# A change to a kernel

A Trainium2 kernel in Tile. Each change is traced through the code before it is run; then its result is given, and at the end why.

## The inputs

From the reference program:

~~~python
D_MODEL = 1024
BATCH = 1
SEQ = 1024
DEPTH = 1
DEC_BATCH = 8
DEC_SEQ = 1
PAST_LEN = 1024
PAGE_SIZE = 128
HEAD_DIM = 64
N_HEADS_A = D_MODEL // 128
N_KV_A = N_HEADS_A // 4
GROUP_A = N_HEADS_A // N_KV_A
CMP_BLK = 32
CMP_STRIDE = 16
SLC_BLK = 64
N_SEL = 16
WINDOW = 512
Q_BLOCK = 128
C_CONV = D_MODEL // 2
CONV_W = 31
N_MEM = 256
N_HEADS_M = 4
D_FF = ((8 * D_MODEL // 3 + 127) // 128) * 128
FFN_CONV_W = 3
ROPE_THETA = 500000.0
ROPE_DIM = HEAD_DIM // 4
EPS = 1e-6
BIG = 1e9
N_ROW_COMP = 4
Q_A_COLS = N_HEADS_A * HEAD_DIM
KV_A_COLS = 3 * 2 * N_KV_A * HEAD_DIM
GATE_A_COLS = 3 * N_HEADS_A
GLU_COLS = 2 * C_CONV
Q_M_COLS = N_HEADS_M * HEAD_DIM
MERGE_COLS = 3 * D_MODEL
IN_COLS = Q_A_COLS + KV_A_COLS + GATE_A_COLS + GLU_COLS + Q_M_COLS + MERGE_COLS
kernel_name = 'nsa_conformer_memory_hybrid_step'
~~~

The reference program's inputs, by name, type and shape:

~~~text
x_prompt: float32 [1, 1024, 1024]
x_sample: float32 [8, 1, 1024]
cache_nsa: float32 [1, 80, 128, 4, 2, 64]
cache_win: float32 [1, 8, 512, 2, 2, 64]
cache_conv: float32 [1, 8, 30, 512]
cache_ffn: float32 [1, 8, 2, 2816]
cache_mem: float32 [1, 8, 256, 2, 4, 64]
page_table: int32 [8, 8]
mem_prompt: float32 [1, 256, 1024]
norm_attn: float32 [1, 1024]
w_in: float32 [1, 1024, 5656]
q_norm: float32 [1, 64]
k_norm: float32 [1, 3, 64]
cmp_pe: float32 [1, 2, 32, 64]
w_cmp: float32 [1, 2, 32, 64, 64]
w_o_nsa: float32 [1, 512, 1024]
conv_w: float32 [1, 31, 512]
conv_b: float32 [1, 512]
conv_ln_g: float32 [1, 512]
conv_ln_b: float32 [1, 512]
w_o_conv: float32 [1, 512, 1024]
norm_mem: float32 [1, 1024]
w_mem_kv: float32 [1, 1024, 512]
mq_norm: float32 [1, 64]
mk_norm: float32 [1, 64]
w_o_mem: float32 [1, 256, 1024]
w_out: float32 [1, 1024, 1024]
norm_ffn: float32 [1, 1024]
w_ffn_up: float32 [1, 1024, 5632]
ffn_conv_w: float32 [1, 3, 2816]
ffn_conv_b: float32 [1, 2816]
w_ffn_down: float32 [1, 2816, 1024]
~~~

## The kernel

This version passes the check below. Parts that the changes do not touch are left out, as marked.

~~~python
import math
from contextlib import ExitStack
import concourse.bass as bass
import concourse.tile as tile
from concourse import mybir
F = mybir.dt.float32
R = mybir.dt.float32r
I32 = mybir.dt.int32
AF = mybir.ActivationFunctionType
OP = mybir.AluOpType
AX = mybir.AxisListType
PSUM = bass.MemoryType.PSUM
DRAM = bass.MemoryType.DRAM
T = 1032
TS = 1024
NB = 8
TW = 344
TH = 516
TP_ = 258
EPS = 1e-6
BIGM = 1e30
TINY = 1.17549435e-38
ROPE_SHUF = [(i + 8) % 16 if i < 16 else i for i in range(32)]
VEC = {}
# ... lines 25 to 29 left out
NVEC = _off
W_Q, W_KV, W_A, W_B, W_QM, W_GM = 0, 4, 10, 14, 18, 20
# ... lines 32 to 35 left out
class Plan:
    LAT = {("PE", "ACT"): 200, ("PE", "DVE"): 290, ("ACT", "DVE"): 150, ("ACT", "PE"): 280, ("DVE", "PE"): 260,
           ("DVE", "ACT"): 180, ("POOL", "PE"): 240, ("ACT", "ACT"): 150, ("DVE", "DVE"): 125, ("POOL", "POOL"): 100,
           ("PE", "PE"): 0}
    def __init__(self):
        self.on, self.opt, self.prio, self.count = False, False, None, 0
        self.acc, self.new, self.wait, self.free, self.done = {}, [], {}, {}, []
    @staticmethod
    def is_ap(x):
        return hasattr(x, "tensor") and hasattr(x, "ap")
    def box(self, x):
        t, ap, off = x.tensor, x.ap, x.offset
        if bass.MemoryType.DRAM in str(x.space):
            return t.name, (0, 1, off, off + 1 + sum((n - 1) * abs(s) for s, n in ap)), None
        if t.name not in self.at:
            return t.name, (0, 128, 0, 512), None
        s0 = ap[0][0]
        start, end = self.at[t.name]
        p, f = off // s0, start + off % s0
        return "sbuf", (p, p + ap[0][1], f, f + 1 + sum((n - 1) * abs(s) for s, n in ap[1:])), (start, end, t.name)
    def touch(self, o, name, box, tile, write):
        t = tile if tile else (box[2], box[3], name)
        for part in range(t[0] // 512, (t[1] - 1) // 512 + 1):
            l = self.acc.setdefault((name, part), [])
            for b, q, w, u in l:
                if (write or w) and q is not o:
                    if u[2] == t[2]:
                        hit = b[0] < box[1] and box[0] < b[1] and b[2] < box[3] and box[2] < b[3]
                    else:
                        hit = u[0] < t[1] and t[0] < u[1]
                    if hit:
                        o.deps[q] = o.deps.get(q, False) or (w and not write)
            if write:
                l[:] = [e for e in l if not (box[0] <= e[0][0] and e[0][1] <= box[1] and
                                             (box[2] <= e[3][0] and e[3][1] <= box[3] if e[3][2] != t[2] else
                                              box[2] <= e[0][2] and e[0][3] <= box[3]))]
            l.append((box, o, write, t))
    def record(self, eng, method, f, a, k):
# ... lines 74 to 90 left out
        if eng == "PE":
            self.touch(o, "group " + a[0].tensor.name, (0, 1, 0, 1), None, k.get("start", True))
        if method == "activation" and a[2] not in (AF.Copy, AF.Square):
            self.touch(o, "table", (0, 1, 0, 1), None, False)
        o.ns, o.lat = self.cost(eng, method, a, k, outs, ins)
# ... lines 96 to 98 left out
    def record_any(self, forms):
        o, outs, ins = self.record(*forms[0])
        o.alts = {}
        for eng, method, f, a, k in forms:
            o.alts[eng] = ((lambda f=f, a=a, k=k: f(*a, **k)),) + self.cost(eng, method, a, k, outs, ins)
    def table(self, eng, fn):
        o = Op()
        o.eng, o.fn, o.n, o.opt, o.prio, o.deps, o.ns, o.lat, o.alts = eng, fn, self.count, False, self.count, {}, 1300.0, 0, None
        self.count += 1
        self.touch(o, "table", (0, 1, 0, 1), None, True)
        self.new.append(o)
    @staticmethod
    def cost(eng, method, a, k, outs, ins):
        def size(x):
            return math.prod(x.shape[1:])
        n = max([size(x) for x in outs + ins if Plan.is_ap(x) and bass.MemoryType.DRAM not in str(x.space)] or [0])
        psum = any(bass.MemoryType.PSUM in str(x.space) for x in ins)
        aps = sum(1 for x in ins if size(x) == 1 and n > 1)
        if "dma" in method:
            x = outs[0]
# ... lines 119 to 125 left out
        if eng == "POOL":
            return (2.1 * n + 150.0 if method == "tensor_tensor" else 0.8333 * n + 161.0 + 83.0 * aps), 0
        two = method in ("tensor_copy", "tensor_scalar", "memset") and not psum
        return (0.52 if two else 1.0417) * n + 69.0 + 61.0 * aps, 0
    def flush(self):
# ... lines 131 to 163 left out
    def enter(self, o):
        o.ready = {e: max([self.after(q, e, raw) for q, raw in o.deps.items()] or [0.0]) for e in (o.alts or (o.eng,))}
        for e in o.ready:
            self.wait.setdefault(e, []).append(o)
    def first(self, e, o):
        end = max(self.free.get(e, 0.0), o.ready[e]) + o.alts[e][1]
        for x in o.alts:
            if x != e:
                t = max(self.free.get(x, 0.0), o.ready[x])
                t += sum(q.alts[x][1] if q.alts else q.ns for q in self.wait[x]
                         if q is not o and (q.prio, q.n) < (o.prio, o.n) and q.ready[x] <= t)
                if t + o.alts[x][1] < end:
                    return False
        return True
    def after(self, q, e, raw):
        if q.eng == e and not raw:
            return q.end
        return q.end + q.lat + self.LAT.get((q.eng, e), 200)
class Engine:
    def __init__(self, plan, name, eng):
        self._p, self._n, self._e = plan, name, eng
    def __getattr__(self, method):
        f = getattr(self._e, method)
        if not self._p.on:
            return f
        return lambda *a, **k: self._p.record(self._n, method, f, a, k)
class Arena:
    def __init__(self, nc, words, table):
        self.nc, self.table, self.live, self.count, self.at, self.twin = nc, table, {}, 0, {}, {}
        self.base = -(-nc.sbuf_base // 32) * 32
        nc.alloc_sbuf_tensor("slab", [128, words], F)
    def tensor(self, name, shape, dtype, word):
        self.count += 1
        x = self.nc.alloc_sbuf_tensor_at(f"{name}_{self.count}", list(shape), dtype, offset=self.base + 4 * word).ap()
        self.at[x.tensor.name] = (word, word + math.prod(shape[1:]))
        return x
    def plain(self, x):
        if x.tensor.name not in self.twin:
            self.twin[x.tensor.name] = self.tensor("plain", x.shape, F, self.at[x.tensor.name][0])
        return self.twin[x.tensor.name]
class Scope:
    def __init__(self, arena, name):
        self.arena, self.name, self.tiles, self.turn = arena, name, {}, {}
        self.at, self.end = arena.table[name]
        self.start = self.at
        for n, x in arena.live.items():
            assert self.end <= x.start or x.end <= self.start, (name, n)
        arena.live[name] = self
    def tile(self, shape, dtype, name, bufs=1):
        l = self.tiles.setdefault(name, [])
        i = self.turn.get(name, -1) + 1
        self.turn[name] = i
        if i < bufs:
            n = math.prod(shape[1:])
            s = self.at
            self.at += -(-n // 8) * 8
            assert self.at <= self.end, (self.name, self.at - self.start)
            x = self.arena.tensor(name, shape, dtype, s)
            l.append(x)
        return l[i % min(bufs, len(l))]
    def close(self):
        del self.arena.live[self.name]
class Banks:
    def __init__(self, pool):
        self.all = [pool.tile([128, 512], F, name=f"bank{i}") for i in range(8)]
        self.turn = {}
    def use(self, **names):
        self.names = {k: [self.all[i] for i in v] for k, v in names.items()}
    def __call__(self, name):
        i = self.turn.get(name, -1) + 1
        self.turn[name] = i
        return self.names[name][i % len(self.names[name])]
def drain(g):
    for _ in g:
        pass
def body(tc, d):
    nc = tc.nc
    top = ExitStack()
    with top:
        pass
        _body(tc, nc, d, top)
GM0, GM1 = 0, 19
E0, LL = ('a', 'vp'), 'pp'
GQ = 'a'
VH, VL = 'p', 'v'
KB, PB, SB, HB, JB, LA = 2, 2, 3, 3, 2, 2
TP, VP = 2, 1
BK, BQ = 'av', 'aav'
PF = (0, 4, 1)
PW, OB = 2, 2
SK = 1
MB = 3
W4, PG, PFB, QL, KL, PHB = ("p", "p"), "a", 2, "v", "v", 4
WORDS = 53200
_REL = {"bp": (25344, 2072), "vm": (24320, 1024), "gp": (13080, 6768), "gp2": (0, 7928), "ap": (19848, 4472), "mp": (0, 8320),
        "x0": (0, 12680), "kcp": (20296, 2304), "kc": (0, 19488), "dq": (22600, 2744), "kd": (9712, 10584), "ke": (0, 21312),
        "q4": (0, 27400), "e1": (0, 20640), "ep": (20640, 3784), "gp5": (20640, 3784)}
LAY = {"cp": (0, 1496), "rp": (1496, 6616), "rw": (6616, 8152), "fs": (6616, 8152), "xb": (28792, 37048), "xt": (8152, 24664),
# ... lines 262 to 267 left out
FP, GSB, OTB, CVP = 0.0, 3, 4, 8e5
AH, BP = 2.5, 4.0
SLK = {'PE': 30.0, 'ACT': 60.0, 'DVE': 60.0, 'POOL': 60.0, 'SP': 60.0}
GP = (2, 5, 8, 11, 14, 17, 20)
HE, LE, UPL, DNL = "ap", "vp", 3, 8
ORD = (7, 6, 5, 4, 3, 2, 1, 0)
RB, RW, TB, VB, KH = 3, 3, 2, 2, 'p'
def _body(tc, nc, d, top):
    dp = top.enter_context(tc.tile_pool(name="dp", bufs=1, space=DRAM))
# ... lines 277 to 279 left out
    bank = Banks(top.enter_context(tc.tile_pool(name="psum", bufs=1, space=PSUM)))
# ... lines 281 to 284 left out
    ET = mybir.EngineType
    MANUAL = {ET.PE, ET.Activation, ET.DVE, ET.Pool}
    plan.on = True
    def table(name):
        plan.table("ACT", lambda: tc.keep_in_program_order(nc.scalar.preload_act_table_set(name)))
    def hi(e, out, in_, scale=None):
        if e == "a":
            act.activation(out, in_, AF.Copy, scale=1.0 if scale is None else scale)
        elif e == "p":
            pool.tensor_scalar(out, in_, 1.0 if scale is None else scale, 0.0, op0=OP.mult, op1=OP.add)
        elif scale is None:
            vec.tensor_copy(out, in_)
        else:
            vec.tensor_scalar(out, in_, scale, None, op0=OP.mult)
    def lo(e, out, in_, h):
        (vec if e == "v" else pool).tensor_tensor(out, in_, h.bitcast(F), op=OP.subtract)
    def either(*forms):
        plan.record_any([(e._n, m, getattr(e._e, m), a, k) for e, m, a, k in forms])
    def hi_(out, in_, engines="ap"):
        f = {"a": (act, "activation", (out, in_, AF.Copy), dict(scale=1.0)),
             "p": (pool, "tensor_scalar", (out, in_, 1.0, 0.0), dict(op0=OP.mult, op1=OP.add)),
             "v": (vec, "tensor_copy", (out, in_), {})}
        either(*[f[e] for e in engines])
    def two_(out, x, y, op, engines="vp"):
        either(*[({"v": vec, "p": pool}[e], "tensor_tensor", (out, x, y), dict(op=op)) for e in engines])
    def lo_(out, in_, h, engines="vp"):
        two_(out, in_, h.bitcast(F), OP.subtract, engines)
    def split_(h, l, x):
        hi_(h, x, HE)
        lo_(l, x, h, LE)
    def halves2(z, x, f):
        act.activation(z, f, AF.Copy, scale=V("hs"))
        vec.scalar_tensor_tensor(x, f, V("hm"), z.bitcast(F), OP.mult, OP.add)
    ident = cp.tile([128, 128], F, name="ident")
    vt = cp.tile([128, NVEC], F, name="vt")
    ones_f = cp.tile([128, 128], F, name="ones_f")
    bd_f = cp.tile([128, 128], F, name="bd_f")
    ones = cp.tile([128, 128], R, name="ones")
    bd = cp.tile([128, 128], R, name="bd")
# ... lines 324 to 329 left out
    def V(n, i=0):
        return vt[:, VEC[n] + i:VEC[n] + i + 1]
    specs = []
    def add_chunk(ap, n):
        ids = []
        for k0 in range(0, n, 4):
            m = min(4, n - k0)
            ids.append((len(specs), k0, m))
            specs.append((ap[:, k0:k0 + m], m))
        return ids
    LEAD = 3
    ws = {"dma": 0, "split": 0, "engines": E0, "lead": LEAD}
    wt_tiles, w_tiles = {}, {}
    def w_dma(i):
        ap, n = specs[i]
        t = rw.tile([128, 4, 128], F, name="wt", bufs=3)
        keep = plan.prio
        if plan.opt:
            plan.prio = ws.get("prio", 5e5)
        sp.dma_start(t[:, :n], ap)
        plan.prio = keep
        wt_tiles[i] = t
    def w_split(i):
# ... lines 353 to 357 left out
        h = rp.tile([128, 4, 128], R, name="wh", bufs=5)
        l = rp.tile([128, 4, 128], R, name="wl", bufs=5)
# ... lines 360 to 364 left out
    def w_get(i):
        while ws["split"] < min(i + ws["lead"], len(specs)):
            while ws["dma"] < min(ws["split"] + 3, len(specs)):
                w_dma(ws["dma"])
                ws["dma"] += 1
            w_split(ws["split"])
            ws["split"] += 1
        while ws["dma"] < min(ws["split"] + 3, len(specs)):
            w_dma(ws["dma"])
            ws["dma"] += 1
        assert ws["split"] - i <= 5
        return w_tiles[i]
    def mm3(ps, wh, wl, xh, xl, start, stop, **k):
        pe.matmul(ps, wh, xh, start=start, stop=False, **k)
        pe.matmul(ps, wh, xl, start=False, stop=False, **k)
        pe.matmul(ps, wl, xh, start=False, stop=stop, **k)
# ... lines 381 to 397 left out
    def rstd(ss, c, y0, ty, n):
        p = ss.shape[0]
        act.activation(y0, ss, AF.Ln, scale=c, bias=EPS)
        act.activation(y0, y0, AF.Exp, scale=-0.5)
        vec.scalar_tensor_tensor(ty, ss, EPS / c, y0, OP.add, OP.mult)
        vec.scalar_tensor_tensor(ty, ty, -0.5 * c, y0, OP.mult, OP.mult)
        vec.scalar_tensor_tensor(ty, ty, 1.5, y0, OP.add, OP.mult)
    hpool, ap_, xp_ = Scope(arena, "hpool"), Scope(arena, "ap"), Scope(arena, "x0")
    H = [(hpool.tile([128, 8, TW], R, name=f"hh{t}"), hpool.tile([128, 8, TW], R, name=f"hl{t}")) for t in range(3)]
    smp = hpool.tile([128, 10, NB], F, name="smp")
    qD = dp.tile([4, 128, T], F, name="qD")
    kvD = dp.tile([6, 128, T], F, name="kvD")
    qmD = dp.tile([2, 128, T], F, name="qmD")
    kmD = dp.tile([2, 128, 256], F, name="kmD")
    cnD = dp.tile([4, 128, T], F, name="cnD")
    omD = dp.tile([2, 128, T], F, name="omD")
    gaD = dp.tile([24, T], F, name="gaD")
    gmD = dp.tile([24, 128, T], F, name="gmD")
    xD = dp.tile([2, 8, 128, TH], F, name="xD")
    gD = dp.tile([22, 128, T], F, name="gD")
# ... lines 418 to 421 left out
    def src(n):
        s = n.rstrip("0123456789")
        m = int(n[len(s):])
        if s == "mem":
            return d.wmem[m]
        return d.w_in[{"a": W_A, "b": W_B, "qm": W_QM, "q": W_Q, "kv": W_KV, "gm": W_GM}[s] + m]
# ... lines 428 to 431 left out
    mh = xp_.tile([128, 8, 256], R, name="mh")
    ml = xp_.tile([128, 8, 256], R, name="ml")
    nrm = xp_.tile([128, 12, 3], F, name="nrm")
# ... lines 435 to 437 left out
    def load_n(t):
        x = xp_.tile([128, 3, 1024], F, name="xn", bufs=2)
        for i, (o, n) in enumerate(tiles[:3 if t < 3 else 2]):
            sp.dma_start(x[:n, i], d.xN[t * TW + o:t * TW + o + n] if t < 3 else d.memN[o:o + n])
        xns[t] = x
# ... lines 443 to 450 left out
    def head_norm1(z, n, dim=128):
        sq = ap_.tile([128, TW], F, name="sq", bufs=3)
        sh = ap_.tile([128, TW], R, name="sqh", bufs=3)
        sl = ap_.tile([128, TW], R, name="sql", bufs=3)
        act.activation(sq[:dim, :n], z, AF.Square)
        hi("p", sh[:dim, :n], sq[:dim, :n])
        lo("p", sl[:dim, :n], sq[:dim, :n], sh[:dim, :n])
        return sh, sl
    def head_norm2(z, n, shl, gain, out, dim=128):
        ss = bank("nn")
        pe.matmul(ss[:dim, :n], bd[:dim, :dim], shl[0][:dim, :n], start=True, stop=False)
        pe.matmul(ss[:dim, :n], bd[:dim, :dim], shl[1][:dim, :n], start=False, stop=True)
        y0 = ap_.tile([128, TW], F, name="y0", bufs=2)
        ty = ap_.tile([128, TW], F, name="ty", bufs=2)
        rstd(ss[:dim, :n], 1.0 / 64, y0[:dim, :n], ty[:dim, :n], n)
        vec.scalar_tensor_tensor(out, z, gain, ty[:dim, :n], OP.mult, OP.mult)
    def norm_in(t, gain, hh, hl):
# ... lines 468 to 470 left out
        for i, (o, n) in enumerate(ts):
            junk = xp_.tile([128, 1024], F, name="junk")
# ... lines 473 to 491 left out
    omT = bp.tile([128, 2, T], F, name="omT")
    vm = Scope(arena, "vm")
    VM = vm.tile([128, 2, 4, 128], R, name="VM")
    def memory():
        for m in range(4):
            ps = bank("pj")
            drain(unit(chunks["mem%d" % m], ps[:, :256], lambda k: (mh[:, k], ml[:, k]), range(8)))
            z = xp_.tile([128, TW], F, name="zm", bufs=4)
# ... lines 500 to 515 left out
    G = gp.tile([128, 4, 30 + T], F, name="G")
    CV = [gp.tile([128, T], F, name="CV")] + [G[:, c, 30:30 + T] for c in range(3)]
    cst = gp.tile([128, 4, NB, 31], F, name="cst")
    cstp = [gp.tile([128, NB, 31], F, name=f"cstp{i}") for i in range(2)]
# ... lines 520 to 534 left out
    def tok(t):
        return slice(t * TW, (t + 1) * TW)
    cfs = {}
    def cf(n):
        if n not in cfs:
            cfs[n] = gp2.tile([128, T], F, name="cf", bufs=2)
        return cfs[n]
    qg = cp.tile([128, 2], F, name="qg")
# ... lines 543 to 545 left out
    def post(n, t, ps):
# ... lines 547 to 551 left out
        if s == "b":
            sg = gp2.tile([128, TW], F, name="zS", bufs=4)
# ... lines 554 to 560 left out
        if s in ("q", "qm") or n in ("kv2", "kv4"):
            z = gp2.tile([128, TW], F, name="zS", bufs=4)
# ... lines 563 to 565 left out
            def second():
# ... lines 567 to 569 left out
                else:
                    head_norm2(z, TW, shl, gain, z)
                    sw = gp2.tile([128, TW], F, name="sw", bufs=2)
# ... lines 573 to 591 left out
            def second():
                if m in (3, 5):
                    vec.tensor_copy(smp[:, 6 if m == 3 else 7], o[:, TS:T])
                    sp.dma_start(kvD[1 if m == 3 else 3], o)
                    sp.dma_start(d.o_rows[3] if m == 3 else d.o_win[1], o)
                else:
                    sp.dma_start(d.o_rows[m], o)
                    sp.dma_start(kvD[4 + m], o)
            return second
        if s == "gm":
            o = hpool.tile([128, TW], F, name="gst", bufs=GSB)
# ... lines 603 to 609 left out
    def flush():
        while later:
            later.pop(0)()
    def project(names, touter=False):
        seq = [(n, t) for t in range(3) for n in names] if touter else [(n, t) for n in names for t in range(3)]
        for n, t in seq:
            ps = bank("pj")
            for c in unit(chunks[n], ps[:, :TW], lambda k: (H[t][0][:, k], H[t][1][:, k]), range(8)):
# ... lines 618 to 631 left out
    ropeC = gp2.tile([128, T], F, name="ropeC")
    ropeS = gp2.tile([128, T], F, name="ropeS")
# ... lines 634 to 637 left out
    gaw = gp2.tile([128, 8, 24], F, name="gaw")
    sp.dma_start(gaw, d.wga)
    gah = gp2.tile([128, 8, 64], R, name="gah")
# ... lines 641 to 643 left out
    gat = gp2.tile([32, T], F, name="gat")
    for t in range(3):
# ... lines 646 to 649 left out
        z = gp2.tile([128, TW], F, name="zS", bufs=4)
# ... lines 651 to 659 left out
    oS = cp.tile([128, NB, 8], F, name="oS")
    mp = Scope(arena, "mp")
    def mem_attention():
        K1 = mp.tile([128, 4, 256], R, name="k1m")
        K2 = mp.tile([128, 4, 256], R, name="k2m")
        KD = arena.plain(K2)
# ... lines 666 to 671 left out
        def load_q(h):
            q = mp.tile([128, T], R, name="qsm", bufs=2)
            for r in range(2):
                sp.dma_start(arena.plain(q)[r * 64:(r + 1) * 64], qmD[h // 2, (h % 2) * 64:(h % 2 + 1) * 64])
            Qs[h] = q
        def stack(h):
            s_ = Qs[h]
            for c in range(3):
                halves2(mp.tile([128, TW], R, name="qz", bufs=1), s_[:, tok(c)], arena.plain(s_)[:, tok(c)])
# ... lines 681 to 685 left out
        def scores(h, ip):
            S = bank("S")
            stt = mp.tile([128, 8], F, name="mst", bufs=3)
            Pm = mp.tile([128, 2, 256], F, name="mP", bufs=MB)
# ... lines 690 to 701 left out
        def values(h, ip):
# ... lines 703 to 707 left out
            ph = mp.tile([128, 512], R, name="mph", bufs=2)
            pl = mp.tile([128, 512], R, name="mpl", bufs=2)
# ... lines 710 to 716 left out
            z = mp.tile([64, 256], F, name="mz", bufs=1)
            act.activation(z, pv[64:128, :256], AF.Copy)
            vec.tensor_tensor(omT[(h % 2) * 64:(h % 2 + 1) * 64, h // 2, ip * 256:(ip + 1) * 256], pv[0:64, :256], z, op=OP.add)
            yield 450.0
        seq = [(h, ip) for h in range(4) for ip in range(4)]
        scores(*seq[0])
        yield 450.0
        for n, (h, ip) in enumerate(seq):
            if ip == 1 and h + 1 < 4:
                stack(h + 1)
            if ip == 3 and h + 2 < 4:
                load_q(h + 2)
            if n + 1 < len(seq):
                scores(*seq[n + 1])
                yield 450.0
            yield from values(h, ip)
    def conv_norm():
        sp.dma_start(d.o_convs, cst)
        for t in range(3):
            ss = bank("nn")
            for c in range(4):
                z = CV[c][:, tok(t)]
                sh = ap_.tile([128, TW], R, name="sqh", bufs=3)
                sl = ap_.tile([128, TW], R, name="sql", bufs=3)
# ... lines 741 to 752 left out
            y0 = ap_.tile([128, TW], F, name="y0", bufs=2)
            ty = ap_.tile([128, TW], F, name="ty", bufs=2)
# ... lines 755 to 766 left out
    KCF = VCF = None
    kcb = cp.tile([64, 4], F, name="kcb")
    idx = hpool.tile([128, NB], I32, name="idx")
    def page_index():
        p1 = bp.tile([128, NB], I32, name="pt1")
        sp.dma_start(p1, d.pt)
        vec.tensor_scalar(idx, p1, 16.0, V("pm"), op0=OP.mult, op1=OP.add)
    def gather(out, src_, b):
        pool.indirect_dma_start(out=out.rearrange("p r c -> p (r c)"), out_offset=None, in_=src_, in_offset=bass.IndirectOffsetOnAxis(ap=idx[:, b:b + 1], axis=0))
    def compress():
        kp = Scope(arena, "kc")
        wch, wcl, rtp = [], [], []
        for c in range(2):
            w = kp.tile([128, 8, 128], F, name="wcf", bufs=1)
            sp.dma_start(w, d.wcmp[c])
            h = kp.tile([128, 8, 128], R, name=f"wch{c}")
            l = kp.tile([128, 8, 128], R, name=f"wcl{c}")
# ... lines 784 to 787 left out
            rf = kp.tile([128, TS], F, name="rf", bufs=1)
            sp.dma_start(rf, kvD[4 + c, :, 0:TS])
            rtp.append((kp.tile([128, 8, 256], R, name=f"rth{c}"), kp.tile([128, 8, 256], R, name=f"rtl{c}")))
            for par in range(2):
                for g in range(2):
# ... lines 793 to 795 left out
                    z = kp.tile([128, 64, 8], F, name="rfz", bufs=1)
                    act.activation(z[par * 64:(par + 1) * 64], i_, AF.Copy)
                    lo("v", ll, z[par * 64:(par + 1) * 64], hh)
            pq = kp.tile([128, 8, 2], F, name="pq", bufs=2)
# ... lines 800 to 803 left out
        def load(b):
            r = kp.tile([128, 8, 256], F, name="raw", bufs=2)
            gather(r, d.cnc, b)
            raw[b] = r
# ... lines 808 to 810 left out
        def ymm(c, rh, rl, n):
            Y = bank("sm")
            for l in range(8):
                mm3(Y[:, :n], wch[c][:, l], wcl[c][:, l], rh[:, l, :n], rl[:, l, :n], l == 0, l == 7)
            return Y
        def comb(Y, ng, dst, c):
            z = kp.tile([64, 4, 64], F, name="cz", bufs=2)
            act.activation(z[:, :ng], Y[64:128, :ng * 64].rearrange("p (s n) -> p s n", n=64), AF.Copy)
            vec.scalar_tensor_tensor(dst[:, :, 0:63], Y[0:64, :ng * 64].rearrange("p (s n) -> p s n", n=64)[:, :, 0:63],
                                     kcb[:, c:c + 1], z[:, :ng, 1:64], OP.add, OP.add)
        for c in range(2):
            vec.memset((KCF, VCF)[c], 0.0)
            Y = ymm(c, rtp[c][0], rtp[c][1], 130)
# ... lines 824 to 827 left out
        for pair in range(4):
            RT = [(kp.tile([128, 8, 256], R, name=f"rth{c}"), kp.tile([128, 8, 256], R, name=f"rtl{c}")) for c in range(2)]
# ... lines 830 to 846 left out
            for c in range(2):
                Y = ymm(c, RT[c][0], RT[c][1], 256)
# ... lines 849 to 851 left out
    K12c = cp.tile([128, 2, 2, 64], R, name="K12c")
    VCP = cp.tile([64, 2, 128], R, name="VCP")
    dqs = _D0()
    def decode_prep():
        dq = sc["dq"] = Scope(arena, "dq")
        Qb = (dq.tile([128, 512], R, name="qbh"), dq.tile([128, 512], R, name="qbl"))
        Qa = (dq.tile([128, 64], R, name="qah"), dq.tile([128, 64], R, name="qal"))
        Qm = (dq.tile([128, 2, 256], R, name="qmh"), dq.tile([128, 2, 256], R, name="qml"))
        kn = (dq.tile([128, 2, 8], R, name="knh"), dq.tile([128, 2, 8], R, name="knl"))
        vn = dq.tile([8, 2, 2, 128], R, name="vn")
        mk = dq.tile([64, 16], F, name="mk")
        g64 = dq.tile([64, 3], F, name="g64")
        dqs.Qb, dqs.Qa, dqs.Qm, dqs.kn, dqs.vn, dqs.mk, dqs.g64 = Qb, Qa, Qm, kn, vn, mk, g64
        kp = Scope(arena, "kd")
        KC = (kp.tile([128, NB, 64], R, name="kch"), kp.tile([128, NB, 64], R, name="kcl"))
        VC = (kp.tile([64, NB, 128], R, name="vch"), kp.tile([64, NB, 128], R, name="vcl"))
        sh = kp.tile([128, 10, 8], R, name="smh")
        sl = kp.tile([128, 10, 8], R, name="sml")
# ... lines 870 to 894 left out
        nat = kp.tile([8, 3, 128], F, name="nat")
# ... lines 896 to 905 left out
        rc = kp.tile([64, 2, 64], F, name="rc")
        sp.dma_start(rc, d.rc)
        kf = KCF.rearrange("p s n -> p (s n)")
        for i in range(4):
            z = kf[:, i * 288:(i + 1) * 288]
            sq = kp.tile([64, 288], F, name="ksq", bufs=2)
            s0 = kp.tile([64, 288], R, name="ks0", bufs=2)
            s1 = kp.tile([64, 288], R, name="ks1", bufs=2)
# ... lines 914 to 919 left out
            y0 = kp.tile([64, 288], F, name="ky0", bufs=2)
            ty = kp.tile([64, 288], F, name="kty", bufs=2)
# ... lines 922 to 924 left out
        sw = kp.tile([64, 18, 64], F, name="ksw")
# ... lines 926 to 929 left out
        kh = kp.tile([64, 18, 64], R, name="kch_")
        kl = kp.tile([64, 18, 64], R, name="kcl_")
# ... lines 932 to 955 left out
        S = bank("S")
# ... lines 957 to 959 left out
        cm = kp.tile([64, 64], F, name="cm")
        sp.dma_start(cm, d.cm64)
        ix = kp.tile([64, 14], F, name="ix")
        sp.dma_start(ix, d.ix14)
        bd4 = kp.tile([64, 64], F, name="bd4")
        sp.dma_start(bd4, d.bd4)
        Pc = kp.tile([64, 64], F, name="Pc")
        st = kp.tile([64, 8], F, name="cst_")
# ... lines 968 to 971 left out
        pc = kp.tile([64, 64], F, name="pc")
# ... lines 973 to 981 left out
        imp = kp.tile([64, 14], F, name="imp")
        e = kp.tile([64, 14], F, name="ime")
# ... lines 984 to 990 left out
        pt2 = kp.tile([64, NB, 16], R, name="cpt")
# ... lines 992 to 998 left out
        z = kp.tile([128, NB, 8], F, name="oz")
# ... lines 1000 to 1005 left out
    def decode():
        Qb, Qa, Qm, kn, vn, mk, g64 = dqs.Qb, dqs.Qa, dqs.Qm, dqs.kn, dqs.vn, dqs.mk, dqs.g64
        kp = Scope(arena, "ke")
        mn = kp.tile([64, 8], F, name="mn")
        sp.dma_start(mn, d.mn)
        sel = kp.tile([16, 12], F, name="sel")
        sp.dma_start(sel, d.sel)
        zero = kp.tile([64, 1], F, name="zero3")
        vec.memset(zero, 0.0)
        raw = {}
        def load(kv, b):
            rs = kp.tile([128, 8, 128], F, name="rs", bufs=RB)
            gather(rs, (d.cnk, d.cnv)[kv], b)
            rw = kp.tile([128, 512], F, name="rw", bufs=RW)
            rm = kp.tile([128, 2, 256], F, name="rm", bufs=RW)
            if kv == 0:
                sp.dma_start(rw, d.cwk[b])
                sp.dma_start(rm, d.cmk[b])
            else:
                sp.dma_start(rw.rearrange("p (t c) -> p t c", c=128), d.cw[b, :, 128:256].rearrange("(t p) c -> p t c", p=128))
                sp.dma_start(rm, d.cmv[b].rearrange("(t p) c -> p t c", p=128))
            raw[kv, b] = (rs, rw, rm)
        todo = [(kv, b) for kv in range(2) for b in range(NB)]
        def load_next():
            if todo:
                load(*todo.pop(0))
# ... lines 1032 to 1034 left out
        st = kp.tile([64, 16], F, name="dst")
        Sb = kp.tile([64, 1552], F, name="Sb")
# ... lines 1037 to 1041 left out
        S = [bank("S"), bank("S"),
             bank("nn")]
        Sm = bank("sm")
        for b in range(NB):
            rs, rw, rm = raw.pop((0, b))
            for n, src_ in enumerate((rs[:, 0:4], rs[:, 4:8], rw, rm.rearrange("p c n -> p (c n)"))):
                kh = kp.tile([128, 512], R, name="kth", bufs=TB)
                kl = kp.tile([128, 512], R, name="ktl", bufs=TB)
# ... lines 1050 to 1059 left out
                else:
                    for c in range(2):
                        q2 = [Qm[x][:, c, b * 32:(b + 1) * 32] for x in range(2)]
                        mm3(Sm[0:32, 0:256], q2[0], q2[1], kh[:, c * 256:(c + 1) * 256], kl[:, c * 256:(c + 1) * 256],
                            b == 0 and c == 0, b == NB - 1 and c == 1)
                yield 650.0
            load_next()
        Pm = kp.tile([32, 256], F, name="dPm")
        mke = kp.tile([64, 128], F, name="mke")
# ... lines 1069 to 1089 left out
        P = kp.tile([128, 12, NB, 16], R, name="dP")
        Pn = kp.tile([8, 2, NB, 16], R, name="dPn")
        P2 = kp.tile([128, 2, NB, 8], R, name="dP2")
        def halves(o, i_, n):
            hi("a", o[..., 0:n], i_)
            lo("v", o[..., n:2 * n], i_, o[..., 0:n])
# ... lines 1096 to 1113 left out
        for b in range(NB):
            rs, rw, rm = raw.pop((1, b))
            vS = kp.tile([128, 12, 2, 128], R, name="vS", bufs=VB)
            vM = kp.tile([128, 2, 2, 256], R, name="vM", bufs=VB)
# ... lines 1118 to 1130 left out
            zs = kp.tile([16, 2, 128], F, name="zs", bufs=2)
            zm = kp.tile([8, 2, 2, 128], F, name="zm", bufs=1)
# ... lines 1133 to 1149 left out
    def side():
# ... lines 1151 to 1162 left out
        KCF = kcp.tile([64, 18, 64], F, name="KCF")
        VCF = kcp.tile([64, 18, 64], F, name="VCF")
# ... lines 1165 to 1169 left out
    def gates(m):
        drain(project(["gm%d" % m]))
    drain(side())
    bp.close()
    oD = dp.tile([4, 128, T], F, name="oD")
    q4 = Scope(arena, "q4")
    zero = q4.tile([128, 1], F, name="zero")
    vec.memset(zero, 0.0)
    mw = q4.tile([128, 640], F, name="mw")
    mc = q4.tile([128, 8, 64], F, name="mc")
    sp.dma_start(mw, d.mw)
    sp.dma_start(mc, d.mc)
    GT = q4.tile([128, 8, 24], F, name="GT")
    VN, KK, QS = {}, {}, {}
    bank.use(**B4)
    def load4():
        return q4.tile([128, 2, 1024], F, name="Ps", bufs=PB)
    def build_k(g, bi):
        kk = q4.tile([128, 2, TS], R, name="KK", bufs=2)
        f = arena.plain(kk)[:, 1]
        for r in range(2):
            sp.dma_start(f[r * 64:(r + 1) * 64], kvD[2 * bi, g * 64:(g + 1) * 64, 0:TS])
        for c in range(2):
            w = slice(c * 512, (c + 1) * 512)
            hi("a", kk[:, 0, w], f[:, w])
            lo("v", kk[:, 1, w], f[:, w], kk[:, 0, w])
        KK[g, bi] = kk
    def build_q(g, hp):
        qs = q4.tile([128, 2, TS], R, name="QS", bufs=2)
        for j in range(2):
            h = 4 * g + 2 * hp + j
            f = arena.plain(qs)[:, j]
            for r in range(2):
                sp.dma_start(f[r * 64:(r + 1) * 64], qD[h // 2, (h % 2) * 64:(h % 2 + 1) * 64, 0:TS])
            for c in range(4):
                halves2(q4.tile([128, 256], R, name="qz"), qs[:, j, c * 256:(c + 1) * 256], f[:, c * 256:(c + 1) * 256])
        QS[g, hp] = qs
    def build_g():
        gaf = load4()[:, 0]
        sp.dma_start(gaf[0:24], gaD[:, 0:TS])
        tr = bank("PT")
        for i in range(8):
            pe.transpose(tr[:, i * 24:(i + 1) * 24], gaf[0:24, i * 128:(i + 1) * 128], ident[0:24, 0:24])
        act.activation(GT, tr[:, 0:192].rearrange("p (i c) -> p i c", c=24), AF.Copy)
    def build_v(bi):
        f = load4()[:, 0]
        sp.dma_start(f, kvD[1 + 2 * bi, :, 0:TS])
        for g in range(2):
            VN[g, bi] = q4.tile([128, 8, 128], R, name=f"VN{g}{bi}")
# ... lines 1219 to 1227 left out
    def unit4(g, i, hp, br):
# ... lines 1229 to 1232 left out
        P = q4.tile([128, 2, 1024 if br == "s" else 704], F, name="P" + br, bufs=2)
        st = q4.tile([128, 24], F, name="st", bufs=6)
# ... lines 1235 to 1237 left out
        for hh in range(2):
            q = qs[:, hh, i * 128:(i + 1) * 128]
            pieces = [(0, n)] if n <= 512 else [(0, n - 512), (n - 512, 512)]
            for x, (c, m) in enumerate(pieces):
                S = bank("S")
# ... lines 1243 to 1253 left out
        if br == "w":
            S = bank("S")
# ... lines 1256 to 1264 left out
        vec.reciprocal(st[:, 8:8 + ns], st[:, 4:4 + ns])
        if br == "w" and i == 0:
            vec.tensor_scalar(st[:, 10:12], st[:, 10:12], V("vd"), None, op0=OP.mult)
        c = (8 if br == "s" else 16) + h
# ... lines 1269 to 1281 left out
        for x, grp in enumerate(groups):
            tr = bank("PT")
            ph = q4.tile([128, 512], R, name="ph", bufs=PHB)
            pl = q4.tile([128, 512], R, name="pl", bufs=PHB)
# ... lines 1286 to 1291 left out
            ng[0] += 1
            if PG[ng[0] % len(PG)] == "p" and w == 128:
                pf = P[:, :, grp[0] * 128:(grp[-1] + 1) * 128].rearrange("p h (y k) -> p y h k", k=128)
                u_, h_, l_ = [z[:, :m].rearrange("p (y h k) -> p y h k", h=2, k=128) for z in (tr, ph, pl)]
# ... lines 1296 to 1301 left out
            for y, kt in enumerate(grp):
                v = VCP[:, g] if kt == "c" else VN[g, bi][:, k0 // 128 + kt]
                first = br == "w" and x == 0 and y == 0
                pe.matmul(pv, v, ph[:w, y * 256:(y + 1) * 256], start=first, stop=False)
            for y, kt in enumerate(grp):
                v = VCP[:, g] if kt == "c" else VN[g, bi][:, k0 // 128 + kt]
                last = br == "s" and x == len(groups) - 1 and y == len(grp) - 1
                pe.matmul(pv, v, pl[:w, y * 256:(y + 1) * 256], start=False, stop=last)
        if br == "s":
            oT = q4.tile([128, 128], F, name="oT", bufs=OTB)
            z = q4.tile([64, 256], F, name="ez")
# ... lines 1313 to 1325 left out
    oz = q4.tile([128, 4, NB], F, name="oz4")
# ... lines 1327 to 1336 left out
    for n, (g, i, hp, br) in enumerate(keys4):
        if (i, br) == (ORD[3], "w"):
            plan.prio = p0 + n + BP
            if hp == 0:
                build_q(g, 1)
            elif g == 0:
                build_q(1, 0)
        if (g, i, hp, br) == (1, ORD[0], 0, "w"):
# ... lines 1345 to 1353 left out
    oC = [e1.tile([128, 4, T], R, name=f"oC{x}") for x in range(2)]
    oM = [e1.tile([128, 2, T], R, name=f"oM{x}") for x in range(2)]
    oN = [e1.tile([128, 4, T], R, name=f"oN{x}") for x in range(2)]
    for x, (X, src_) in enumerate([((oC[0][:, c], oC[1][:, c]), cnD[c]) for c in range(4)] +
                                   [((oM[0][:, c], oM[1][:, c]), omD[c]) for c in range(2)] + [((oN[0][:, c], oN[1][:, c]), oD[c]) for c in range(4)]):
        f = ep.tile([128, T], F, name="ld5", bufs=3)
        sp.dma_start(f, src_)
        if x < 4:
            for t in range(3):
                sg = ep.tile([128, TW], F, name="sg5", bufs=2)
# ... lines 1364 to 1373 left out
    def pj():
        return bank("pj")
    Y = [yp.tile([128, 8, T], R, name=f"y{x}") for x in range(2)]
    branches = ((1, oC, 0, range(0, 4)), (2, oM, 4, range(4, 6)), (0, oN, 6, range(6, 10)))
    gq = {}
    def gate_load(m, br):
        g = gp5.tile([128, T], F, name="g5", bufs=2)
        sp.dma_start(g, gmD[br * 8 + m])
        gq[m, br] = g
    seq5 = [(m, b) for m in range(8) for b in branches]
    gate_load(0, 1)
    for n, (m, (br, X, k0, ks)) in enumerate(seq5):
# ... lines 1386 to 1389 left out
        for t in range(3):
            ps = pj()
            drain(unit(wo_ids[m], ps[:, :TW], lambda k: (X[0][:, k - k0, tok(t)], X[1][:, k - k0, tok(t)]), ks))
            if br == 1:
                yf = gp5.tile([128, TW], F, name=f"yf{t}", bufs=1)
                gq["y", t] = yf
                vec.tensor_tensor(yf, ps[:, :TW], g[:, tok(t)], op=OP.mult)
            else:
                yf = gq["y", t]
                z = gp5.tile([128, TW], F, name="yz", bufs=2)
# ... lines 1400 to 1407 left out
    X2 = [xs.tile([128, 8, TH], F, name=f"x2{h}") for h in range(2)]
# ... lines 1409 to 1413 left out
    XB = {n: [xb.tile([128, 4, TH], R, name=f"B{n}{x}") for x in "hl"] for n in "12"}
    defer = []
    def split(X, z, n):
        split_(X[0][n], X[1][n], z)
    def ffn_rstd(ss):
        y0 = wp.tile([128, TH], F, name="y0_")
        ty = wp.tile([128, TH], F, name="ty_")
        for x in range(2):
            rstd(ss[x][:, :TP_], 1.0 / 1024, y0[:, pieces[x]], ty[:, pieces[x]], TP_)
        return ty
    def ffn_z(h, k, ty):
        z = X2[h][:, k]
        vec.scalar_tensor_tensor(z, z, V("nf", k), ty, OP.mult, OP.mult)
        return z
    def run_defer():
        old = list(defer)
        del defer[:]
        for f in old:
            f()
    norm0 = []
    for h in range(2):
        ss = [bank("ss") for x in range(2)]
        for m in range(8):
            for x in range(2):
# ... lines 1438 to 1443 left out
                sq = wp.tile([128, TP_], F, name="sq_", bufs=3)
                sh = wp.tile([128, TP_], R, name="sqh_", bufs=3)
                sl = wp.tile([128, TP_], R, name="sql_", bufs=3)
# ... lines 1447 to 1449 left out
                def sums(m=m, ss=ss[x], sh=sh, sl=sl):
                    pe.matmul(ss[:, :TP_], ones, sh, start=(m == 0), stop=False)
                    pe.matmul(ss[:, :TP_], ones, sl, start=False, stop=(m == 7))
# ... lines 1453 to 1464 left out
                def one(k=k):
                    split(XB["12"[k // 4]], ffn_z(0, k, ty0), (slice(None), k % 4))
                norm0.append(one)
    yp.close()
    rw.close()
    xt = Scope(arena, "xt")
    for n in "6753":
        XB[n] = [xt.tile([128, 4, TH], R, name=f"B{n}{x}") for x in "hl"]
    t2_ = arena.tensor("t2", [128, 4, TH], F, arena.at[XB["3"][1].tensor.name][0])
    uS = [us.tile([128, 2 + T], F, name=f"uS{i}") for i in range(2)]
    ty1 = ffn_rstd(ss)
    wst = {"raw": 0, "prep": 0, "slot": 0}
    raws, slot = {}, {}
    s1t = [wx.tile([128, 512], F, name="s1"), us.tile([128, 512], F, name="s1")]
    rawt = [wx.tile([128, 1024], F, name=f"raw{i}") for i in range(4)]
    NU = 22
    units = [("u", p) if v == 0 else ("v", p) for p in range(11) for v in range(2)]
    dgroups = [(0, 4), (4, 4), (8, 4), (12, 4), (16, 4), (20, 2)]
    units += [("d", j, p) for j in range(len(dgroups)) for p in range(4)]
    PR = "1267453"
    seq = [(n, p) for n in range(2) for p in "12"] + [(0, "6"), (1, "6")] + [(n, p) for n in range(2) for p in PR[3:]]
    seq += [(n, p) for n in range(2, len(units)) for p in PR]
    def raw_load(n):
        u = units[n]
        if u[0] == "d":
            c0, nc_ = dgroups[u[1]]
            t = rawt[n % 2][:, :nc_ * 256].rearrange("p (c m) -> p c m", m=256)
            sp.dma_start(t, d.wdn[u[2]][:, c0:c0 + nc_])
            k = nc_ // 2
            raws[n] = {(i, j): t[:, j * k:(j + 1) * k, i * 128:(i + 1) * 128] for i in range(2) for j in range(2)}
            return
        raws[n] = {}
        for i in range(2):
            t = rawt[(2 * n + i) % 4].rearrange("p (c m) -> p c m", m=128)
            sp.dma_start(t, d.wup[(22 if u[0] == "v" else 0) + 2 * u[1] + i])
            for j in range(2):
                raws[n][i, j] = t[:, 4 * j:4 * j + 4]
    def add(out, x, y, op):
        two_(out, x, y, op)
    def w_prep(j):
        n, p = seq[j]
        if n not in raws:
            raw_load(n)
        r = raws[n]
        k = r[0, 0].shape[1]
        s1 = (s1t[n % 2] if n < NU else s1t[0][:, n % 2 * 256:])[:, :k * 128].rearrange("p (c m) -> p c m", m=128)
        if p == "6":
            add(s1, r[1, 0], r[1, 1], OP.add)
            add(r[1, 0], r[0, 0], r[1, 0], OP.subtract)
            add(r[0, 0], s1, r[0, 0], OP.subtract)
        elif p == "7":
            if n + 1 < len(units) and n + 1 not in raws:
                raw_load(n + 1)
        elif p == "3":
            add(r[0, 1], r[0, 1], r[0, 0], OP.subtract)
        src_ = {"1": r[0, 0], "2": r[0, 1], "6": r[0, 0], "5": s1, "3": r[0, 1], "7": r[1, 0], "4": r[1, 1]}[p]
        if units[n][0] == "d":
            i = wst["slot"]
            wst["slot"] += 1
            i, q = i // 2, i % 2 * 2
        else:
            i, q = wst["slot"] // 2, 0
            wst["slot"] += 2
        if i not in slot:
            slot[i] = [rp.tile([128, 4, 128], R, name=nm, bufs=5) for nm in ("wh", "wl")]
        h, l = [x[:, q:q + k] for x in slot[i]]
        split_(h, l, src_)
        w_tiles["s", j] = (h, l)
    def product(j, B, lead):
        n, p = seq[j]
        while wst["prep"] < min(j + lead + 1, len(seq)):
            w_prep(wst["prep"])
            wst["prep"] += 1
# ... lines 1538 to 1542 left out
        for x in range(2):
            o = ps[x][:, :TP_]
            for y in range(k):
                mm3(o, wh[:, y], wl[:, y], B[p][0][:, y, pieces[x]], B[p][1][:, y, pieces[x]],
                    y == 0 and p in "152", y == k - 1 and p in "432", skip_group_check=p != "2")
            yield x, o
    bk = {}
    bank.use(A=(0, 1, 2, 3), B=(4, 5), C=(6, 7))
    fs = Scope(arena, "fs")
    FS = fs.tile([128, 22, NB, 3], F, name="FS")
    UO = fs.tile([128, 22, 2], F, name="UO")
    sp.dma_start(FS, d.cffn)
    v11 = v1.tile([128, TH], F, name="v11")
    vS = {(0, 0): v11, (0, 1): fs.tile([128, TH], F, name="v12")}
    gA = {}
    def take_u(c, i):
        u = uS[i]
        a = fa.tile([128, T], F, name="ua", bufs=4)
# ... lines 1561 to 1566 left out
        s3 = fs.tile([128, NB, 3], F, name="s3", bufs=2)
# ... lines 1568 to 1573 left out
    def up_product(j):
        n, p = seq[j]
        kind, pr = units[n]
        for x, ps in product(j, XB, UPL):
            def out(i, h):
                if kind == "u":
                    return uS[i][:, 2 + h * TH + x * TP_:2 + h * TH + (x + 1) * TP_]
                return vS[i, h][:, pieces[x]]
            if p in "167":
                act.activation(out(*{"1": (0, 0), "6": (0, 1), "7": (1, 1)}[p]), ps, AF.Copy)
            elif p in "235":
                o = out(*{"2": (0, 0), "3": (0, 1), "5": (1, 1)}[p])
                vec.tensor_tensor(o, o, ps, op=OP.add)
            elif kind == "u":
                act.activation(out(1, 0), ps, AF.Copy)
            else:
                a = gA[2 * pr + 1][:, pieces[x]]
                vec.tensor_tensor(a, a, ps, op=OP.mult)
        if kind == "u" and p in "35":
            take_u(2 * pr + (p == "5"), int(p == "5"))
        if kind == "v":
# ... lines 1595 to 1604 left out
    A_ = (slice(None),)
    def sub(o, x, y):
        two_(o, x, y, OP.subtract)
    def norm1(p):
        for k in range(4):
            t2, a, b = t2_[:, k], Z1[:, k], Z1[:, k + 4]
            if p == 0:
                two_(a, a, ty1, OP.mult)
                two_(t2, a, Z0[:, k], OP.add)
                split(XB["6"], t2, A_ + (k,))
            elif p == 1:
                split(XB["7"], a, A_ + (k,))
                two_(b, b, ty1, OP.mult)
            elif p == 2:
                sub(Z0[:, k + 4], Z0[:, k + 4], t2)
                split(XB["4"], Z0[:, k + 4], A_ + (k,))
            elif p == 3:
                sub(Z0[:, k], b, t2)
                split(XB["5"], Z0[:, k], A_ + (k,))
# ... lines 1624 to 1628 left out
    XB["4"] = [x4.tile([128, 4, TH], R, name=f"B4{x}") for x in "hl"]
    late = {(1, "1"): 1, (0, "6"): 2, (1, "6"): 3, (0, "7"): 4}
    table("gelu_apprx_tanh_and_others")
    def g_load(g, part):
        c0, n = dgroups[g]
        k = n // 2
        sp.dma_start((rB if part else rA)[:, :k], gD[c0 + part * k:c0 + (part + 1) * k].rearrange("c p t -> p c t"))
    nup = 7 * NU
    for j in range(nup):
        if j == nup - 14:
            ga = Scope(arena, "ga")
            rA = ga.tile([128, 2, T], F, name="rA")
            g_load(0, 0)
        up_product(j)
        if seq[j] in late:
            norm1(late[seq[j]])
        if seq[j] == (0, "7"):
            xs.close()
            fa = Scope(arena, "fa")
            vS[1, 1] = fa.tile([128, TH], F, name="v22")
# ... lines 1649 to 1653 left out
    S_ = {n: Scope(arena, n) for n in ("g0a", "g0b", "g1a", "g1b", "fs", "acc", "acc0", "ra", "rb")}
    rB = S_["g0b"].tile([128, 2, T], F, name="rB")
    tmp = S_["fs"].tile([128, 2, TH], F, name="tmp")
    acc = [S_["acc0"].tile([128, T], F, name=f"acc{m}") for m in range(2)] + [S_["acc"].tile([128, T], F, name=f"acc{m}") for m in range(2, 8)]
    xr = [S_[n].tile([128, TH], F, name="xr") for n in ("ra", "rb")]
    GB = [{}, {}]
    for p, sc_ in zip("1267453", ("g0b", "g0b", "g0b", "g0a", "g0a", "g0a", "g0a")):
        GB[0][p] = [S_[sc_].tile([128, 2, TH], R, name=f"G{p}{x}") for x in "hl"]
    for p, sc_ in zip("1267453", ("g1a",) * 6 + ("g1b",)):
        GB[1][p] = [S_[sc_].tile([128, 2, TH], R, name=f"G{p}{x}") for x in "hl"]
    def g_prep(g):
# ... lines 1665 to 1668 left out
        X = GB[g % 2]
        def sp_(p, f):
            split_(X[p][0][n_], X[p][1][n_], f)
# ... lines 1672 to 1693 left out
    for g in range(len(dgroups)):
        if g + 1 < len(dgroups):
            g_load(g + 1, 0)
            g_load(g + 1, 1)
        ahead = g_prep(g + 1) if g + 1 < len(dgroups) else iter(())
        for p in range(4):
            for q in range(7):
                if p * 7 + q in GP:
                    next(ahead, None)
                P = seq[j][1]
                for x, ps in product(j, {q: [v[:, :dgroups[g][1] // 2] for v in w] for q, w in GB[g % 2].items()}, DNL):
                    def o(i, h):
                        return acc[2 * p + i][:, h * TH + x * TP_:h * TH + (x + 1) * TP_]
                    t_ = {"1": ((0, 0),), "2": ((0, 0),), "6": ((0, 1),), "7": ((1, 1),), "4": ((1, 0),), "5": ((1, 1),), "3": ((0, 1),)}[P]
                    for i, h in t_:
                        if g == 0 and P in "1674":
                            act.activation(o(i, h), ps, AF.Copy)
                        else:
                            vec.tensor_tensor(o(i, h), o(i, h), ps, op=OP.add)
                j += 1
            if p == 3:
                drain(ahead)
            if 0 < g < 5:
                m, h = 2 * p + (g - 1) // 2, (g - 1) % 2
                x_ = xr[p % 2]
                sp.dma_start(x_, xD[h, m])
                two_(acc[m][:, h * TH:(h + 1) * TH], acc[m][:, h * TH:(h + 1) * TH], x_, OP.add)
            if g == len(dgroups) - 1:
                for m in range(2 * p, 2 * p + 2):
                    for h in range(2):
                        y = slice(h * TH, (h + 1) * TH)
# ... lines 1725 to 1728 left out
_OUTS = {
# ... lines 1730 to 1733 left out
def _constants():
# ... lines 1735 to 1738 left out
    def rope(pos):
        ang = pos.astype(f)[None, :] * inv[:, None]
        C = np.ones((64, len(pos)), f)
        S = np.zeros((64, len(pos)), f)
        C[0:8] = C[8:16] = np.cos(ang)
        S[0:8] = -np.sin(ang)
        S[8:16] = np.sin(ang)
        return C, S
    C, S = rope(np.concatenate([np.arange(1024), np.full(8, 1024)]))
    c["ropeC"], c["ropeS"] = np.concatenate([C, C]), np.concatenate([S, S])
    end = np.arange(64) * 16 + 31
    C, S = rope(end)
# ... lines 1751 to 1762 left out
    c["ix14"] = np.tile(np.arange(1, 15, dtype=f), (64, 1))
# ... lines 1764 to 1766 left out
    m[:, 0:8] = np.tile(np.eye(8, dtype=f), (2, 1))
    m[0:8, 8:12] = np.tile(np.eye(4, dtype=f), (2, 1))
    c["sel"] = m
    return c
def _pack(x):
    import numpy as np
    A = np.ascontiguousarray
    x = {k: np.asarray(v) for k, v in x.items()}
    o = dict(_constants())
    def chunked(w, cols):
        k = w.shape[0] // 128
        return A(w.reshape(k, 128, cols // 128, 128).transpose(2, 1, 0, 3))
# ... lines 1779 to 1811 left out
    def put(n, a):
        v[:, VEC[n]:VEC[n] + a.shape[1]] = a
# ... lines 1814 to 1832 left out
def _unpack(r):
    import numpy as np
    A = np.ascontiguousarray
# ... lines 1836 to 1847 left out
def _build(arrays, stop=9):
    import concourse.bacc as bacc
    nc = bacc.Bacc("TRN2", target_bir_lowering=False, num_devices=1)
    d = _D()
    d.stop = stop
    for n, a in arrays.items():
        setattr(d, n, nc.dram_tensor("in_" + n, a.shape, mybir.dt.from_np(a.dtype), kind="ExternalInput").ap())
    for n, shape in _OUTS.items():
        setattr(d, n, nc.dram_tensor(n, shape, F, kind="ExternalOutput").ap())
    with tile.TileContext(nc) as tc:
        body(tc, d)
    return nc
def kernel(**inputs):
    from concourse.bass_utils import run_bass_kernel_spmd
    arrays = _pack(inputs)
    nc = _build(arrays)
    r = run_bass_kernel_spmd(nc, [{"in_" + n: a for n, a in arrays.items()}], core_ids=[0])
    return _unpack(r.results[0])
~~~

## The check

Each version is built for the chip and then run in the instruction-level simulator with its race detector on. The run must end, and the outputs must be finite and agree with the reference within bounds. A version can fail by a data race, a semaphore race, a deadlock, NaN or inf, wrong values, a read of memory that it has not written, or a refusal by the build. The simulator fills memory that was never written with NaN and refuses most reads of bytes that still belong to an earlier tile. Tile gives a tile its slot at its first write; tiles of one tag take their slots in the order in which the code first writes them, while other ready work may be reordered; a deadlock over slots is found when the kernel is built.

## Change 1, to the kernel above

~~~diff
--- before.py
+++ after.py
@@ -1481,9 +1481,9 @@
     units = [("u", p) if v == 0 else ("v", p) for p in range(11) for v in range(2)]
     dgroups = [(0, 4), (4, 4), (8, 4), (12, 4), (16, 4), (20, 2)]
     units += [("d", j, p) for j in range(len(dgroups)) for p in range(4)]
-    PR = "1267453"
+    PR, PD = "1267453", "1265734"
     seq = [(n, p) for n in range(2) for p in "12"] + [(0, "6"), (1, "6")] + [(n, p) for n in range(2) for p in PR[3:]]
-    seq += [(n, p) for n in range(2, len(units)) for p in PR]
+    seq += [(n, p) for n in range(2, len(units)) for p in (PR if n < NU else PD)]
     def raw_load(n):
         u = units[n]
         if u[0] == "d":
@@ -1512,7 +1512,7 @@
             add(s1, r[1, 0], r[1, 1], OP.add)
             add(r[1, 0], r[0, 0], r[1, 0], OP.subtract)
             add(r[0, 0], s1, r[0, 0], OP.subtract)
-        elif p == "7":
+        elif p == ("7" if n < NU else "5"):
             if n + 1 < len(units) and n + 1 not in raws:
                 raw_load(n + 1)
         elif p == "3":
@@ -1706,7 +1706,7 @@
                         return acc[2 * p + i][:, h * TH + x * TP_:h * TH + (x + 1) * TP_]
                     t_ = {"1": ((0, 0),), "2": ((0, 0),), "6": ((0, 1),), "7": ((1, 1),), "4": ((1, 0),), "5": ((1, 1),), "3": ((0, 1),)}[P]
                     for i, h in t_:
-                        if g == 0 and P in "1674":
+                        if g == 0 and P in "1654":
                             act.activation(o(i, h), ps, AF.Copy)
                         else:
                             vec.tensor_tensor(o(i, h), o(i, h), ps, op=OP.add)
~~~

### Trace

1. Hunks in order.
 - Hunk 1 adds `PD = "1265734"` and uses it in `seq` for `n >= NU` (22), the down-projection units. This affects the order of products, of weight preps and of PSUM bank chains.
 - Hunk 2 moves the prefetch `raw_load(n + 1)` of those units from product "7" to "5". It touches `rawt` and `raws`.
 - Hunk 3 changes which products copy into `acc` at `g == 0`: "1674" becomes "1654". It touches `acc[2 * p + i]`.

2. Length and indices of `seq`. The first two units give 4 + 2 + 8 = 14 entries, and units 2 to 21 give 140, so `nup = 7 * NU` = 154 still falls at the first "d" entry. PD is a permutation of 1..7. The down loop reads `P = seq[j][1]`, and `product` reads the same entry, so no index assumes the old order. `late` names only n = 0 and 1, which are unchanged.

3. Do the weight operands still hold the right values at each prep? For n = 22, "1" reads r[0,0] and "2" reads r[0,1]. "6" then writes s1 = r10 + r11, r10 = r00 - r10 and r00 = s1 - r00, and is split from r00. "5" reads s1, complete since "6". "7" reads r10, complete since "6". "3" does r01 -= r00, after "2" read r01 and after "6" set r00. "4" reads the untouched r11. Every source has its old value. "7", "4" and "5" only read theirs, so permuting them is harmless.

4. Could s1 be overwritten early? For n = 22 the view starts at column 0, for n = 23 at 256, each k * 128 <= 256 wide. n = 24 rewrites column 0 at its own "6", recorded after the "5" of n = 22, and `touch` adds the dependency on that reader. This closes.

5. Prefetch. At n = 21, `"7" if n < NU` still loads unit 22 into `rawt[0]`; unit 21 uses (42 % 4) = 2 and 3. At n = 22, "5" is entry 3, where "7" stood in PR, so unit 23 loads into `rawt[1]` at the same position. At n = 23, `rawt[0]` is reloaded after all seven preps of n = 22 have been recorded, "3" and "4" included. At n = 45, `n + 1 < len(units)` (46) stops it. Size is at most 4 * 256 = 1024 words. In unit 22 and later, "7" falls through to a false "3" test. This closes.

6. Weight slots. For "d", `i // 2` and `i % 2 * 2` count preps, not letters, so the five `wh`/`wl` buffers rotate as before. `split_` is recorded before the matmul that reads it.

7. PSUM chains. Starts are `p in "152"` and stops `p in "432"`. The chains are 1,6,7,4, then 5,3, then 2 alone. The new order runs 1,2,6,5,7,3,4: 5 opens its chain between 6 and 7, and 3 comes before 4. Do 5 and 7 share a bank, so that 5's start breaks chain 1? The choice is in omitted lines of `product`. Printed: `bank.use(A=(0, 1, 2, 3), B=(4, 5), C=(6, 7))` and a dictionary `bk`, three names for three chains. The opening sequence already holds the chain of unit 0 open while unit 1 starts its own, so chains are kept separately there. The Trainium skill's PSUM page says a start clears bits over the bank it writes, so separate banks do not disturb each other. The omitted lines leave a residual doubt.

8. Bank reads between chain steps. ACT reads P1+P6, then 7 writes that bank; `touch` records a write after a read. Likewise ACT's read of P5 precedes 3's matmuls. Each is ordered.

9. Values in `acc`. At g = 0, (0,0): 1 copies, 2 adds. (0,1): 6 copies, 3 adds P5+P3. (1,1): 5 copies P5, 7 adds P1+P6+P7. (1,0): 4 copies. Each quadrant's first writer is a copy, and no add reads an unwritten `acc`. The sum of (1,1) is unchanged but commuted. For g > 0 all add.

10. B operands are fetched as `B[p]` by letter. `GB[g % 2]` for the next group is filled by `ahead` and drained at p == 3, before that group starts; its other parity is a different scope. Letter order inside a group does not matter. Output work follows all seven products.

11. Weighing. No certain fault was found. The riskiest access is the add of 7 into `acc` (1,1) at g = 0, closed by `P in "1654"`, which makes 5 the first copy. The interleaved chains rest on the banks A, B and C. A pass is forecast.

Verdict before the run: it passes the check (chance of passing: 88 in 100).

### Result

The version passed the check.

## Why change 1 passed

A near version read memory that it had not written, or went out of bounds:

~~~text
RuntimeError: Attempt to read data for sbuf tensor acc1_302_380 (id: 308) accessed memory that's potentially conflicting with
  - g5_244_322 (line 197, 
~~~

From that version to this one:

~~~diff
--- before.py
+++ after.py
@@ -1707,5 +1707,5 @@
                     t_ = {"1": ((0, 0),), "2": ((0, 0),), "6": ((0, 1),), "7": ((1, 1),), "4": ((1, 0),), "5": ((1, 1),), "3": ((0, 1),)}[P]
                     for i, h in t_:
-                        if g == 0 and P in "1674":
+                        if g == 0 and P in "1654":
                             act.activation(o(i, h), ps, AF.Copy)
                         else:
~~~

The place most likely to break is the first touch of the (1,1) part of each pair of `acc` tiles, which is the second half of `acc[2 * p + 1]`. With `PD = "1265734"`, product "5" reaches it before "7". At `g == 0`, `if g == 0 and P in "1654":` makes "5" a copy, so the later "7" adds to written bytes. "1", "6" and "4" likewise copy first into (0,0), (0,1) and (1,0), while "2" comes after "1" and "3" after "6".

The near version differs only in keeping "1674". There "5" would run `vec.tensor_tensor(o(i, h), o(i, h), ps, op=OP.add)` on bytes that still belonged to an earlier tile. The message fits: a read of `acc1`, in conflict with `g5`. At p = 0 and i = 1, `acc[2 * p + i]` is `acc[1]`. It does not print the instruction, so the add of "5" is the likely reader. "7" would then also have copied over the partial sum, but no run shows that.

The deciding rule comes from the code and the message: the first product to reach an accumulator part must copy. In the kernel before the change "7" preceded "5" in `PR`, so "1674" was right there. The other risk, chain 5 opening while chain 1 is still open, rests on bank choices in left-out lines of `product`; the simulator run passed.

On a chip. No chip run of this version is shown, and a pass in the simulator leaves that open.

The trace in hindsight. The forecast was right. Step 9 decided it: "5 copies P5, 7 adds P1+P6+P7". The near version's refused read of `acc1` confirms that access as the risk. Recounted: 14 + 140 = 154 entries, 46 units, "5" at entry 3, rawt[0] for unit 22. 

Step 7 rested on left-out lines of `product` and said so. The printed opening order supports it further: (0,"5") and (0,"3") run while unit 1's chain is open after (1,"6"). The pass settles that doubt for the simulator. Step 10 leaned on `g_prep`, partly left out.

To carry over. When the order of products that share accumulators is changed, recompute for each accumulator part which product comes first, and check that the list of copying products names exactly those.
